# Moving the second half of each FFN hidden product from VectorE to GpSimd, with a new semaphore for the first half

A Trainium2 kernel in raw Bass, reviewed for correctness before it was run.

## The reference

~~~python
import jax, jax.numpy as jnp
from jax import lax
import numpy as np
D_MODEL = 1024
BATCH = 1
SEQ = 512
DEPTH = 2
DEC_BATCH = 1
DEC_SEQ = 64
PAST_LEN = 128
CHUNK = 64
N_MIXERS = 2
N_POOL_LAYERS = (DEPTH + 1) // N_MIXERS
N_MLSTM_LAYERS = DEPTH // N_MIXERS
POOL_WINDOWS = (2, 4, 8, 16)
POOL_GROUPS = len(POOL_WINDOWS)
POOL_GROUP_WIDTH = D_MODEL // POOL_GROUPS
POOL_HIST = max(POOL_WINDOWS) - 1
MLSTM_HEADS = 4
MLSTM_DQK = D_MODEL // (2 * MLSTM_HEADS)
MLSTM_DV = D_MODEL // MLSTM_HEADS
MLSTM_QK = MLSTM_HEADS * MLSTM_DQK
MLSTM_V = MLSTM_HEADS * MLSTM_DV
MLSTM_IN = 2 * MLSTM_QK + 2 * MLSTM_V + 2 * MLSTM_HEADS
D_FF = 2816
EPS = 1e-6
kernel_name = 'pool_mlstm_macaron_stream_step'
def _rmsnorm(x, g):
    x32 = x.astype(jnp.float32)
    y = x32 * lax.rsqrt(jnp.mean(x32 * x32, axis=-1, keepdims=True) + EPS) * g.astype(jnp.float32)
    return y.astype(x.dtype)
def _swiglu(u, w_in, w_out):
    h = u @ w_in
    a, b = h[..., :D_FF], h[..., D_FF:]
    return (jax.nn.silu(a) * b) @ w_out
def _pool_mixer(u, hist, pos0, w_pool, b_pool, scale):
    B, S, _ = u.shape
    ext = jnp.concatenate([hist.astype(u.dtype), u], axis=1)
    ext32 = ext.astype(jnp.float32)
    csum = jnp.pad(jnp.cumsum(ext32, axis=1), ((0, 0), (1, 0), (0, 0)))
    pos = pos0 + jnp.arange(S)
    hi = csum[:, POOL_HIST + 1:POOL_HIST + 1 + S]
    means = []
    for g, w in enumerate(POOL_WINDOWS):
        c = slice(g * POOL_GROUP_WIDTH, (g + 1) * POOL_GROUP_WIDTH)
        lo = csum[:, POOL_HIST + 1 - w:POOL_HIST + 1 - w + S, c]
        cnt = jnp.minimum(pos + 1, w).astype(jnp.float32)
        means.append((hi[..., c] - lo) / cnt[None, :, None])
    d = jnp.concatenate(means, axis=-1) - ext32[:, POOL_HIST:]
    d = d.reshape(B, S, POOL_GROUPS, POOL_GROUP_WIDTH)
    y = jnp.einsum('bsgc,gce->bsge', d, w_pool.astype(jnp.float32)).reshape(B, S, D_MODEL)
    y = (y + b_pool.astype(jnp.float32)) * scale.astype(jnp.float32)
    return y.astype(u.dtype), ext[:, -POOL_HIST:]
def _mlstm_cell(q, k, v, log_i, log_f, C0, n0, m0):
    B, S, H, _ = q.shape
    L = min(CHUNK, S)
    NC = S // L
    def blocks(a):
        a = a.reshape((B, NC, L, H) + a.shape[3:])
        return jnp.moveaxis(a, (1, 3), (0, 2))
    causal = jnp.tril(jnp.ones((L, L), dtype=bool))
    def step(carry, xs):
        C, n, m = carry
        qc, kc, vc, ic, fc = xs
        b = jnp.cumsum(fc, axis=-1)
        log_d = jnp.where(causal, b[..., :, None] - b[..., None, :] + ic[..., None, :], -jnp.inf)
        log_state = b + m[..., None]
        m_t = jnp.maximum(jnp.max(log_d, axis=-1), log_state)
        w_intra = jnp.exp(log_d - m_t[..., None])
        w_state = jnp.exp(log_state - m_t)
        s = jnp.einsum('bhtd,bhsd->bhts', qc, kc) * w_intra
        num = jnp.einsum('bhts,bhsv->bhtv', s, vc) + w_state[..., None] * jnp.einsum('bhvd,bhtd->bhtv', C, qc)
        den = jnp.sum(s, axis=-1) + w_state * jnp.einsum('bhd,bhtd->bht', n, qc)
        h = num / jnp.maximum(jnp.abs(den), jnp.exp(-m_t))[..., None]
        m_new = m_t[..., -1]
        w_carry = jnp.exp(b[..., -1] + m - m_new)
        w_write = jnp.exp(b[..., -1:] - b + ic - m_new[..., None])
        C_new = w_carry[..., None, None] * C + jnp.einsum('bhsv,bhsd->bhvd', vc * w_write[..., None], kc)
        n_new = w_carry[..., None] * n + jnp.einsum('bhs,bhsd->bhd', w_write, kc)
        return (C_new, n_new, m_new), h
    init = (C0.astype(jnp.float32), n0.astype(jnp.float32), m0.astype(jnp.float32))
    xs = (blocks(q), blocks(k), blocks(v), blocks(log_i), blocks(log_f))
    (C, n, m), h = lax.scan(step, init, xs)
    h = jnp.moveaxis(h, (0, 2), (1, 3)).reshape(B, S, H, MLSTM_DV)
    return h, (C, n, m)
def _mlstm_mixer(u, C0, n0, m0, w_in, b_i, b_f, g_norm, w_out):
    B, S, _ = u.shape
    p = u @ w_in
    o0 = 2 * MLSTM_QK + MLSTM_V
    g0 = o0 + MLSTM_V
    q = p[..., :MLSTM_QK].astype(jnp.float32).reshape(B, S, MLSTM_HEADS, MLSTM_DQK) * (MLSTM_DQK ** -0.5)
    k = p[..., MLSTM_QK:2 * MLSTM_QK].astype(jnp.float32).reshape(B, S, MLSTM_HEADS, MLSTM_DQK)
    v = p[..., 2 * MLSTM_QK:o0].astype(jnp.float32).reshape(B, S, MLSTM_HEADS, MLSTM_DV)
    o = p[..., o0:g0].astype(jnp.float32)
    log_i = p[..., g0:g0 + MLSTM_HEADS].astype(jnp.float32) + b_i.astype(jnp.float32)
    log_f = jax.nn.log_sigmoid(p[..., g0 + MLSTM_HEADS:].astype(jnp.float32) + b_f.astype(jnp.float32))
    h, state = _mlstm_cell(q, k, v, log_i, log_f, C0, n0, m0)
    h = h * lax.rsqrt(jnp.mean(h * h, axis=-1, keepdims=True) + EPS)
    h = h.reshape(B, S, MLSTM_V) * g_norm.astype(jnp.float32)
    y = (jax.nn.sigmoid(o) * h).astype(u.dtype) @ w_out
    return y, state
def _trunk(x, pool_hist, mC, mn, mm, pos0, norm_ffn1, ffn1_w_in, ffn1_w_out, norm_mix, pool_w, pool_b,
           pool_scale, mlstm_w_in, mlstm_b_i, mlstm_b_f, mlstm_norm, mlstm_w_out, norm_ffn2, ffn2_w_in,
           ffn2_w_out, norm_final):
    pool_new, C_new, n_new, m_new = [], [], [], []
    for i in range(DEPTH):
        j = i // N_MIXERS
        x = x + 0.5 * _swiglu(_rmsnorm(x, norm_ffn1[i]), ffn1_w_in[i], ffn1_w_out[i])
        u = _rmsnorm(x, norm_mix[i])
        if i % N_MIXERS == 0:
            y, hist = _pool_mixer(u, pool_hist[j], pos0, pool_w[j], pool_b[j], pool_scale[j])
            pool_new.append(hist.astype(pool_hist.dtype))
        else:
            y, (C, n, m) = _mlstm_mixer(u, mC[j], mn[j], mm[j], mlstm_w_in[j], mlstm_b_i[j], mlstm_b_f[j],
                                        mlstm_norm[j], mlstm_w_out[j])
            C_new.append(C.astype(mC.dtype))
            n_new.append(n.astype(mn.dtype))
            m_new.append(m.astype(mm.dtype))
        x = x + y
        x = x + 0.5 * _swiglu(_rmsnorm(x, norm_ffn2[i]), ffn2_w_in[i], ffn2_w_out[i])
    return _rmsnorm(x, norm_final), jnp.stack(pool_new), jnp.stack(C_new), jnp.stack(n_new), jnp.stack(m_new)
def setup_inputs(seed: int = 0) -> dict:
    key = jax.random.key(seed)
    ks = jax.random.split(key, 24)
    f32 = jnp.float32
    def nrm(k, shape, scale):
        return jax.random.normal(k, shape, f32) * scale
    b_f = jnp.broadcast_to(jnp.linspace(3.0, 6.0, MLSTM_HEADS, dtype=f32), (N_MLSTM_LAYERS, MLSTM_HEADS))
    return {
        'x_prompt': nrm(ks[0], (BATCH, SEQ, D_MODEL), 1.0),
        'x_sample': nrm(ks[1], (DEC_BATCH, DEC_SEQ, D_MODEL), 1.0),
        'state_pool': nrm(ks[2], (N_POOL_LAYERS, DEC_BATCH, POOL_HIST, D_MODEL), 1.0),
        'state_mlstm_C': nrm(ks[3], (N_MLSTM_LAYERS, DEC_BATCH, MLSTM_HEADS, MLSTM_DV, MLSTM_DQK), 0.1),
        'state_mlstm_n': nrm(ks[4], (N_MLSTM_LAYERS, DEC_BATCH, MLSTM_HEADS, MLSTM_DQK), 0.1),
        'state_mlstm_m': nrm(ks[5], (N_MLSTM_LAYERS, DEC_BATCH, MLSTM_HEADS), 0.5),
        'norm_ffn1': 1.0 + nrm(ks[6], (DEPTH, D_MODEL), 0.05),
        'ffn1_w_in': nrm(ks[7], (DEPTH, D_MODEL, 2 * D_FF), D_MODEL ** -0.5),
        'ffn1_w_out': nrm(ks[8], (DEPTH, D_FF, D_MODEL), D_FF ** -0.5),
        'norm_mix': 1.0 + nrm(ks[9], (DEPTH, D_MODEL), 0.05),
        'pool_w': nrm(ks[10], (N_POOL_LAYERS, POOL_GROUPS, POOL_GROUP_WIDTH, POOL_GROUP_WIDTH), POOL_GROUP_WIDTH ** -0.5),
        'pool_b': nrm(ks[11], (N_POOL_LAYERS, D_MODEL), 0.02),
        'pool_scale': 1.0 + nrm(ks[12], (N_POOL_LAYERS, D_MODEL), 0.1),
        'mlstm_w_in': nrm(ks[13], (N_MLSTM_LAYERS, D_MODEL, MLSTM_IN), D_MODEL ** -0.5),
        'mlstm_b_i': nrm(ks[14], (N_MLSTM_LAYERS, MLSTM_HEADS), 0.1),
        'mlstm_b_f': b_f + nrm(ks[15], (N_MLSTM_LAYERS, MLSTM_HEADS), 0.1),
        'mlstm_norm': 1.0 + nrm(ks[16], (N_MLSTM_LAYERS, MLSTM_V), 0.05),
        'mlstm_w_out': nrm(ks[17], (N_MLSTM_LAYERS, MLSTM_V, D_MODEL), MLSTM_V ** -0.5),
        'norm_ffn2': 1.0 + nrm(ks[18], (DEPTH, D_MODEL), 0.05),
        'ffn2_w_in': nrm(ks[19], (DEPTH, D_MODEL, 2 * D_FF), D_MODEL ** -0.5),
        'ffn2_w_out': nrm(ks[20], (DEPTH, D_FF, D_MODEL), D_FF ** -0.5),
        'norm_final': 1.0 + nrm(ks[21], (D_MODEL,), 0.05),
    }
def reference(x_prompt, x_sample, state_pool, state_mlstm_C, state_mlstm_n, state_mlstm_m, norm_ffn1,
              ffn1_w_in, ffn1_w_out, norm_mix, pool_w, pool_b, pool_scale, mlstm_w_in, mlstm_b_i, mlstm_b_f,
              mlstm_norm, mlstm_w_out, norm_ffn2, ffn2_w_in, ffn2_w_out, norm_final):
    weights = (norm_ffn1, ffn1_w_in, ffn1_w_out, norm_mix, pool_w, pool_b, pool_scale, mlstm_w_in, mlstm_b_i,
               mlstm_b_f, mlstm_norm, mlstm_w_out, norm_ffn2, ffn2_w_in, ffn2_w_out, norm_final)
    B = x_prompt.shape[0]
    zero_pool = jnp.zeros((N_POOL_LAYERS, B, POOL_HIST, D_MODEL), state_pool.dtype)
    zero_C = jnp.zeros((N_MLSTM_LAYERS, B, MLSTM_HEADS, MLSTM_DV, MLSTM_DQK), state_mlstm_C.dtype)
    zero_n = jnp.zeros((N_MLSTM_LAYERS, B, MLSTM_HEADS, MLSTM_DQK), state_mlstm_n.dtype)
    zero_m = jnp.zeros((N_MLSTM_LAYERS, B, MLSTM_HEADS), state_mlstm_m.dtype)
    y_prompt, pool_p, C_p, n_p, m_p = _trunk(x_prompt, zero_pool, zero_C, zero_n, zero_m, 0, *weights)
    y_sample, pool_s, C_s, n_s, m_s = _trunk(x_sample, state_pool, state_mlstm_C, state_mlstm_n,
                                             state_mlstm_m, PAST_LEN, *weights)
    return (y_prompt, y_sample, pool_p, C_p, n_p, m_p, pool_s, C_s, n_s, m_s)
_drawn_inputs = setup_inputs
def setup_inputs(seed=0):
    import zlib
    import numpy as np
    out = dict(_drawn_inputs(seed))
    spreads = {}
    factors = {'state_mlstm_n': 8.0, 'state_mlstm_m': 8.0, 'mlstm_norm': 3.12}
    for name, (base, spread) in spreads.items():
        noise = np.random.default_rng([zlib.crc32(name.encode()), seed]).standard_normal(out[name].shape)
        drawn = base * np.exp(spread * noise) if base else spread * noise
        out[name] = __import__('jax').numpy.asarray(drawn.astype(out[name].dtype))
    for name, factor in factors.items():
        out[name] = (out[name] * factor).astype(out[name].dtype)
    return out
~~~

## The kernel before

This version passed the check below.

Parts that the change does not touch are left out, as marked.

~~~python
import concourse.bass as bass
from concourse import mybir
P = 128
D_MODEL = 1024
DT = D_MODEL // P
KP = DT // 2
SEQ, DEC_SEQ = 512, 64
TOK = SEQ + DEC_SEQ
HALF = TOK // 2
D_FF = 2816
FT = D_FF // P
PAIRS = FT // 2
HIST = 15
GROUPS = 4
U_STRIDE = (TOK + HIST + 15) // 16 * 16
IN, NEXT, START, LAST, BAND = 0, 128, 128 + HIST, 128 + 2 * HIST, 128 + 2 * HIST + DEC_SEQ
HEADS = 4
DV = 256
C_ROW = (HEADS * (DV + 1) * 4 + 31) // 32 * 32
CH = 128
NB = SEQ // CH + 1
EPS = 1e-6
N_PROJ = 3 * DT
ENTRY = 4 * P
RING = 8
OUT_UNIT = (6, 5)
PIECES = ("nB11", "T1", "nB21", "nB22", "nT3", "T2", "nT4")
MOVING = {"M1": "nB11", "M2": "nB21", "M3": "nB22", "M4": "nT4", "M5": "T1", "M6": "T2", "M7": "nT3"}
# ... lines 29 to 40 left out
COLD, WARM = product_orders()
def order_of(f, ph):
    return COLD if f < 2 and ph == 0 else WARM
ROOT_AT = (6, 6, 4, 4)
TURN_ROOT_AT = ((8, 9, 10, 11), (8, 9, 10, 11), (5, 6, 7, 8), (5, 6, 7, 8))
PARTS = ((0, 2), (2, 4), (4, 7))
# ... lines 47 to 99 left out
AT, KEYS, PLACE, LEAVES, RAW_AFTER, SLOT, TURN = unit_tables()
U_POOL, U_M, U_MOUT, U_END = AT["pool", 0], AT["gates",], AT["mout", 0], len(KEYS)
def encoder_step(nc, a):
    F32, F32R = mybir.dt.float32, mybir.dt.float32r
    ALU, ACT = mybir.AluOpType, mybir.ActivationFunctionType
# ... lines 105 to 134 left out
    rows_at = region(4 * TOK * 4)
    tmp = sb("tmp", [P, 2, TOK], at=rows_at)
    sumsq, sq = sb("sumsq", [P, TOK], at=rows_at + 2 * TOK * 4), sb("sq", [P, TOK], at=rows_at + 3 * TOK * 4)
    side_at = region(7 * HALF * 4)
# ... lines 139 to 142 left out
    s2_buf = [side[:, 3 + s, :] for s in range(2)]
    up_buf = [side[:, 5 + s, :] for s in range(2)]
    hall = region(2 * PAIRS * TOK * 4)
    hall_end = hall + 2 * PAIRS * TOK * 4
# ... lines 147 to 197 left out
    assert sq8_at + DT * TOK * 4 <= hall_end
    diag = sb("diag", [P, NB, P], at=hall)
    assert GROUPS * BAND <= 2 * TOK
    row = [sb(f"row{n}", [4, TOK], at=rows_at + n * TOK * 4) for n in range(4)]
    r_a, r_f, r_e, r_m = row
    ps = nc.alloc_psum_tensor("ps", [P, 8, 512], F32)
    def pair(b):
        return ps[:, b:b + 2, 0:HALF]
    def halves(ap):
        return ap.rearrange("p (h n) -> p h n", h=2)
    def f32(ap):
        return ap.bitcast(F32)
    def p_bank(n):
        return ps[:, n % 3, 0:HALF]
    def r_bank(n):
        return ps[:, 3 + n % 2, 0:HALF]
    def q_bank(f, ph, n):
        return ps[:, 2 if n == 1 and order_of(f.i, ph) is COLD else 5, 0:HALF]
    def out_bank(j):
        return 4 + 2 * (j % 2)
    sem = nc.alloc_semaphore
    raw_landed = [sem(f"raw_landed{s}") for s in range(2)]
    a12_landed, a22_landed = [sem(f"a12_landed{s}") for s in range(2)], sem("a22_landed")
    a11_landed = [sem(f"a11_landed{s}") for s in range(2)]
    a21_landed = [sem(f"a21_landed{s}") for s in range(2)]
    s1_summed = [sem(f"s1_summed{s}") for s in range(2)]
    s3_summed = [sem(f"s3_summed{s}") for s in range(2)]
    s4_summed = [sem(f"s4_summed{s}") for s in range(2)]
    s2_summed = sem("s2_summed")
    hi_split, lo_split, unit_used = sem("hi_split"), sem("lo_split"), sem("unit_used")
    x_landed = [sem(f"x_landed{j}") for j in range(DT)]
    gains_landed, consts_landed = sem("gains_landed"), sem("consts_landed")
    ngains_made = sem("ngains_made")
    mean_made, consts_made = sem("mean_made"), sem("consts_made")
    x_ready, x_part, gate_halved = sem("x_ready"), sem("x_part"), sem("gate_halved")
    u_hi_ready, u_ready = sem("u_hi_ready"), sem("u_ready")
    negs_made = [sem("negs_even_made"), sem("negs_odd_made")]
    sums_made = [sem("sums_even_made"), sem("sums_odd_made")]
    u7_hi = [sem(f"u7_hi{p}") for p in range(3)]
    u7_made = [sem(f"u7_made{p}") for p in range(3)]
    s1_copied, s5_copied, s2_copied = sem("s1_copied"), sem("s5_copied"), sem("s2_copied")
    gate_first, gate_second, up_second = sem("gate_first"), sem("gate_second"), sem("up_second")
    gate_scaled, silu_done, h_made = sem("gate_scaled"), sem("silu_done"), sem("h_made")
    h_hi_ready, h_ready = sem("h_hi_ready"), sem("h_ready")
    sq_step, sumsq_ready = sem("sq_step"), sem("sumsq_ready")
    sq_last, sumsq_full, sq8_made = sem("sq_last"), sem("sumsq_full"), sem("sq8_made")
    hist_psum, hist_root, hist_rms = sem("hist_psum"), sem("hist_root"), sem("hist_rms")
    norm_psum, norm_root, rstd_ready = sem("norm_psum"), sem("norm_root"), sem("rstd_ready")
    diag_ready, spread, rstd_copied = sem("diag_ready"), sem("spread"), sem("rstd_copied")
    dve_order = sem("dve_order")
    stores = sem("stores")
    class Ffn:
        def __init__(self, i, norm, w_in, w_out):
            self.i, self.norm, self.w_in, self.w_out = i, norm, w_in, w_out
        def unit(self, ph, *what):
            return AT[(self.i, ph) + what]
        def pair(self, ph, n):
            return (self.i * 2 + ph) * PAIRS + n
    ffn_a = Ffn(0, 0, a["ffn1_in"][0], a["ffn1_out"][0])
    ffn_b = Ffn(1, 2, a["ffn2_in"][0], a["ffn2_out"][0])
    ffn_c = Ffn(2, 3, a["ffn1_in"][1], a["ffn1_out"][1])
    ffn_d = Ffn(3, 5, a["ffn2_in"][1], a["ffn2_out"][1])
    N_POOL, N_MIX, N_FINAL = 1, 4, 6
    N_POOL_OUT = 2
    SUM_TURN = {N_POOL: 1, 3: 2, N_MIX: 3, 5: 4, N_FINAL: 5}
    def even_stage(f, kp):
        if f is ffn_b and kp >= 2:
            return halves((xt if kp == 2 else sq)[:, :])
        return stage(f, kp)[:, 0:2, :]
    def stage(f, kp):
        if f is ffn_b:
            return side if kp % 2 else spare
        return side if f is ffn_c else stages[kp]
    hist_hi, hist_lo, bands_landed = sem("hist_hi"), sem("hist_lo"), sem("bands_landed")
    z_dve, z_act = sem("z_dve"), sem("z_act")
    state_step, state_made = sem("state_step"), sem("state_made")
    pool_psum, bias_added = sem("pool_psum"), sem("bias_added")
    pool_out_done, m_out_done, c_out_done = sem("pool_out_done"), sem("m_out_done"), sem("c_out_done")
    state_landed, sel_made = sem("state_landed"), sem("sel_made")
    proj_read = sem("proj_read")
    gate_abs, gate_exp, gate_log = sem("gate_abs"), sem("gate_exp"), sem("gate_log")
    rows_ready, enm_row = sem("rows_ready"), sem("enm_row")
    core_psum, dve_took, act_took = sem("core_psum"), sem("dve_took"), sem("act_took")
    ends_ready, factors_ready = sem("ends_ready"), sem("factors_ready")
    expo_ready, expo_done = sem("expo_ready"), sem("expo_done")
    q_factor, q_scaled = sem("q_factor"), sem("q_scaled")
    upd_psum, state_ready = sem("upd_psum"), sem("state_ready")
    out_psum, out_read = sem("out_psum"), sem("out_read")
    act_order, squares = sem("act_order"), sem("squares")
# ... lines 287 to 291 left out
    SAMPLE_COL = 39
# ... lines 293 to 303 left out
    AFTER_V = [[("cols", 0), ("mb", 0)], [("mb", 1), ("mb", 2)], [("mb", 3), ("vt", 0)],
               [("vt", 1), ("sk", 0)], [("vt", 2), ("sk", 1)], [("vt", 3), ("sk", 2)],
               [("vt", 4), ("vt", 5), ("sk", 3)], [("vt", 6), ("sk", 4)], [("vt", 7)]]
    ITEM_AT = [sum(map(len, AFTER_V[:t])) for t in range(10)]
    ALL_ITEMS = sum(AFTER_V, [])
# ... lines 309 to 311 left out
    IN_O = [(("vt", 7), ("upd", 0)), (("out", 0), ("upd", 1)), (("out", 1), ("upd", 2)),
            (("out", 2), ("upd", 3)), (("out", 3), ("upd", 4)), (("out", 4), None),
            (None, None), (None, None)]
    ROUNDS = [(0, 2, CH), (2, 4, CH), (4, 5, DEC_SEQ)]
    BEFORE_ROOT = [2, 4, 5]
# ... lines 317 to 319 left out
    with block as block:
        @block.sync
        def _(sp):
# ... lines 323 to 326 left out
            def load_a21(f, ph, n):
                g = f.pair(ph, n)
                if g >= 2:
                    sp.wait_ge(s2_summed, g - 1)
                sp.dma_start(raw_x[g % 2][:, :], f.w_in[ph * PAIRS + n, 2, :, :]).then_inc(a21_landed[g % 2], 16)
            def load_a11(f, ph, n):
                g = f.pair(ph, n)
                if g >= 2:
                    sp.wait_ge(lo_split, RAW_AFTER[f.unit(ph, "M1", n)] + 1)
                sp.dma_start(raw_y[g % 2][:, :], f.w_in[ph * PAIRS + n, 0, :, :]).then_inc(a11_landed[g % 2], 16)
            def load_a12(f, ph, n):
                u = f.unit(ph, "M2", n)
                if RAW_AFTER[u] >= 0:
                    sp.wait_ge(lo_split, RAW_AFTER[u] + 1)
                g = f.pair(ph, n)
                sp.dma_start(raw_a12[g % 2][:, :], f.w_in[ph * PAIRS + n, 1, :, :]).then_inc(a12_landed[g % 2], 16)
            def load_a22(f, ph, n):
# ... lines 344 to 413 left out
        def _(pool):
# ... lines 415 to 420 left out
            pool.memset(one_col[:, :], 1.0)
            pool.memset(ident[:, :], 0.0)
            pool.memset(dd[:, :, :], 0.0).then_inc(consts_made, 1)
            pool.wait_ge(consts_made, 1)
            pool.affine_select(out=ident[:, :], in_=ident[:, :], compare_op=ALU.not_equal, fill=1.0,
                               base=0, pattern=[[-1, P]], channel_multiplier=1).then_inc(consts_made, 1)
            steps = [0]
            def square(j, first, last, done=sumsq_ready):
                if first:
                    pool.tensor_tensor(sumsq[:, :], x[:, j, :], x[:, j, :], ALU.mult).then_inc(sq_step, 1)
                    steps[0] += 1
                    return
                pool.wait_ge(sq_step, steps[0])
                pool.tensor_tensor(sq[:, :], x[:, j, :], x[:, j, :], ALU.mult).then_inc(sq_step, 1)
                steps[0] += 1
                pool.wait_ge(sq_step, steps[0])
                add = pool.tensor_tensor(sumsq[:, :], sumsq[:, :], sq[:, :], ALU.add)
                if last:
                    add.then_inc(done, 1)
                else:
                    add.then_inc(sq_step, 1)
                    steps[0] += 1
            def squares_after(norm, tiles, count=DT):
                if tiles[0] == 0:
                    pool.wait_ge(norm_psum, norm)
                for j in tiles:
                    pool.wait_ge(x_ready, DT * norm + j + 1)
                    square(j, j == 0, j == count - 1)
            def add_s1(f, ph, n):
                g = f.pair(ph, n)
                pool.wait_ge(a21_landed[g % 2], 16 * (g // 2 + 1))
                pool.dma_start(raw_x[g % 2][:, :], f.w_in[ph * PAIRS + n, 3, :, :], accum_op=ALU.add) \
                    .then_inc(s1_summed[g % 2], 16)
            def add_s3(f, ph, n):
                g = f.pair(ph, n)
                pool.wait_ge(s2_summed, g + 1)
                pool.wait_ge(lo_split, f.unit(ph, "M1", n) + 1)
                pool.dma_start(raw_y[g % 2][:, :], f.w_in[ph * PAIRS + n, 2, :, :], accum_op=ALU.add) \
                    .then_inc(s3_summed[g % 2], 16)
            def add_s4(f, ph, n):
                g = f.pair(ph, n)
                pool.wait_ge(lo_split, f.unit(ph, "M6", n) + 1)
                pool.dma_start(raw_z[g % 2][:, :], f.w_in[ph * PAIRS + n, 1, :, :], accum_op=ALU.add) \
                    .then_inc(s4_summed[g % 2], 16)
            def add_rest(f, ph):
                add_s4(f, ph, 0)
                add_s1(f, ph, 2)
                add_s4(f, ph, 1)
                add_s1(f, ph, 3)
                for n in range(2, PAIRS):
                    add_s3(f, ph, n)
                    add_s4(f, ph, n)
                    if n + 2 < PAIRS:
                        add_s1(f, ph, n + 2)
            def add_s1_first(f, ph):
                add_s1(f, ph, 0)
                add_s1(f, ph, 1)
            def add_s3_first(f, ph):
                add_s3(f, ph, 0)
                add_s3(f, ph, 1)
            def add_phases(f, following=None):
                add_rest(f, 0)
                add_s1_first(f, 1)
                add_s3_first(f, 1)
                add_rest(f, 1)
                if following is not None:
                    add_s1_first(following, 0)
            add_s1_first(ffn_a, 0)
            add_s3_first(ffn_a, 0)
            add_phases(ffn_a, ffn_b)
            squares_after(1, range(DT - 1), DT - 1)
            add_s3_first(ffn_b, 0)
            pool.wait_ge(state_step, DT)
            pool.wait_ge(hist_rms, 1)
            for s in range(2):
                last = pool.tensor_tensor(state[:, s, :, :], state[:, s, :, :],
                                          rms_col[:, 4 + HIST * s:4 + HIST * (s + 1)].unsqueeze(1)
                                          .to_broadcast([P, DT, HIST]), ALU.mult)
            last.then_inc(state_made, 1)
            pool.wait_ge(state_made, 1)
            for s, name in enumerate(("pool_prompt", "pool_sample")):
                pool.dma_start(a[name], state[:, s, :, :]).then_inc(pool_out_done, 16)
            add_phases(ffn_b, ffn_c)
            squares_after(3, range(DT - 1))
            add_s3_first(ffn_c, 0)
            squares_after(3, (DT - 1,))
            add_phases(ffn_c)
            squares_after(4, range(DT))
            pool.wait_ge(norm_psum, N_MIX + 1)
            pool.memset(later[:, :], 0.0)
            pool.memset(sel[:, :, :], 0.0).then_inc(sel_made, 1)
            pool.wait_ge(sel_made, 1)
            pool.affine_select(out=sel[:, :, :], in_=sel[:, :, :], compare_op=ALU.not_equal, fill=1.0,
                               base=0, pattern=[[-1, HEADS], [0, P]], channel_multiplier=1) \
                .then_inc(sel_made, 1)
            pool.affine_select(out=later[:, :], in_=later[:, :], compare_op=ALU.is_ge, fill=1e30,
                               base=0, pattern=[[1, P]], channel_multiplier=-1)
            pool.memset(v_one[:, :, :, DV:DV + 1], 1.0).then_inc(sel_made, 1)
            for c in range(NB):
# ... lines 520 to 530 left out
            for j in range(N_POOL_OUT):
                pool.wait_ge(rstd_copied, 1)
                pool.tensor_tensor(x[:, j, :], tmp[:, j, :], rstd[:, :], ALU.mult).then_inc(out_pool, 1)
        @block.scalar
        def _(act):
# ... lines 536 to 612 left out
                act.activation(sq8[:, j, :], x[:, j, :], ACT.Square).then_inc(sq8_made, 1)
            def root(norm):
                act.wait_ge(norm_psum, norm + 1)
                act.activation(halves(rstd[:, :]), pair(6), ACT.Sqrt, bias=eps_col[:, :]) \
                    .then_inc(norm_root, 1)
            def last_square(norm):
                act.activation(warm[:, :], eps_col[:, :], ACT.Sqrt)
                act.wait_ge(x_ready, DT * (norm + 1))
                act.wait_ge(sumsq_ready, SUM_TURN[norm])
                act.activation(sq[:, :], x[:, DT - 1, :], ACT.Square).then_inc(sq_last, 1)
            def root_cols(norm, n):
                act.wait_ge(norm_psum, norm + 1)
                act.activation(rms_col[:, 0:n], ps[:, 6, 0:n], ACT.Sqrt, bias=eps_col[:, :])
                act.activation(rms_col[0:DEC_SEQ, SAMPLE_COL:SAMPLE_COL + 1],
                               ps[0:DEC_SEQ, 6, SAMPLE_COL:SAMPLE_COL + 1], ACT.Sqrt,
                               bias=eps_col[0:DEC_SEQ, :]).then_inc(norm_root, 1)
            def first_copy(f, ph, n):
                g = f.pair(ph, n)
                act.wait_ge(unit_used, f.unit(ph, "M1", n) + 1)
                if g >= 2:
                    act.wait_ge(gate_first, g - 1)
                if n == 1 and ph == 0:
                    act.wait_ge(x_ready, DT * f.norm + DT)
                elif n == 1:
                    act.wait_ge(x_part, DT * f.i + DT)
                act.activation(s1_buf[n % 2], p_bank(n), ACT.Copy).then_inc(s1_copied, 1)
            def second_copy(f, ph, n):
                g = f.pair(ph, n)
                act.wait_ge(unit_used, f.unit(ph, "M6", n) + 1)
                if g >= 2:
                    act.wait_ge(gate_second, g - 1)
                act.activation(s2_buf[n % 2], p_bank(n), ACT.Copy).then_inc(s2_copied, 1)
            def fifth_copy(f, ph, n):
                g = f.pair(ph, n)
                if ph == 0 and n == 1:
                    act.wait_ge(u7_made[1], KP * f.i + KP)
                act.wait_ge(unit_used, f.unit(ph, "M5", n) + 1)
                if g >= 2:
                    act.wait_ge(up_second, g - 1)
                act.activation(s5_buf[n % 2], r_bank(n), ACT.Copy).then_inc(s5_copied, 1)
            def silu(f, ph, n):
                act.wait_ge(gate_scaled, f.pair(ph, n) + 1)
                act.activation(tmp[:, n % 2, :], tmp[:, n % 2, :], ACT.Silu).then_inc(silu_done, 1)
            def h_high(f, ph, n):
                act.wait_ge(h_made, f.pair(ph, n) + 1)
                act.activation(h_hi[:, n, :], tmp[:, n % 2, :], ACT.Copy).then_inc(h_hi_ready, 1)
            def ffn_in(f, ph):
                cold = order_of(f.i, ph) is COLD
                for t, (prod, n) in enumerate(order_of(f.i, ph)):
                    u = f.unit(ph, prod, n)
                    if prod == "M1":
                        first_copy(f, ph, n)
                    elif prod == "M5":
                        fifth_copy(f, ph, n)
                    elif prod == "M6":
                        second_copy(f, ph, n)
                    if (prod, n) == ("M4", PAIRS - 1):
                        silu(f, ph, PAIRS - 1)
                        h_high(f, ph, PAIRS - 2)
                    if (prod, n) != ("M3", PAIRS - 1):
                        ahead(u)
                    if ph == 0 and t == ROOT_AT[f.i]:
                        root(f.norm)
                    if prod == "M5" and n >= 2:
                        h_high(f, ph, n - 2)
                    if prod == "M7" and n > cold:
                        silu(f, ph, n - 1)
                    elif prod == "M3" and n == 0 and cold:
                        silu(f, ph, 0)
                h_high(f, ph, PAIRS - 1)
            def pool_bias(j):
                act.wait_ge(u_ready, j + 1)
                if j < DT - 1:
                    act.wait_ge(sq_step, max(1, 2 * j))
                act.activation(x[:, j, :], x[:, j, :], ACT.Identity, bias=pool_bs[:, j:j + 1]) \
                    .then_inc(bias_added, 1)
            def ffn_out(f, ph, following=None, norm=None, dst=None, square=None):
                for j in range(DT):
                    ahead(f.unit(ph, "out", j, 0))
                    if square is not None and j == DT - 1:
                        last_square(square)
                    if following is not None or norm is not None:
                        act.wait_ge(x_ready, DT * (f.norm + 1) + j + 1)
                    if norm is not None:
                        u_high(j, norm, dst)
                        if norm == N_POOL and j >= 2:
                            pool_bias(j - 2)
                    elif following is not None:
                        if j % 2:
# ... lines 702 to 823 left out
            def item(kind, n, k):
                b = 4 + 2 * (k % 2)
                if kind == "mb":
                    act.wait_ge(core_psum, k + 1)
                    act.activation(halves(m_b[:, n, :]), pair(b), ACT.Copy).then_inc(act_took, 1)
                elif kind == "vt":
                    act.wait_ge(core_psum, k + 1)
# ... lines 831 to 855 left out
            def y_high(j):
                act.wait_ge(y_read, j + 1)
                act.activation(um_hi[:, j, 0:TOK], tmp[:, j % 2, :], ACT.Copy).then_inc(y_hi, 1)
            order = 0
            for j in range(DT):
# ... lines 861 to 863 left out
                elif middle:
                    c = middle[1]
                    _, L = block_cols(c)
# ... lines 867 to 925 left out
            for j in range(N_POOL_OUT):
                act.activation(tmp[:, j, :], x[:, j, :], ACT.Copy, scale=gains[:, N_FINAL, j:j + 1])
            root_cols(N_FINAL, 4)
            act.wait_ge(spread, 1)
            act.activation(halves(rstd[:, :]), pair(6), ACT.Copy).then_inc(rstd_copied, 1)
        @block.vector
        def _(dve):
# ... lines 933 to 1005 left out
            def rstd_part(norm, q):
                dve.wait_ge(norm_root, norm + 1)
                at = slice(q * (TOK // 4), (q + 1) * (TOK // 4))
                part = dve.reciprocal(rstd[:, at], rstd[:, at])
                if q == 3:
                    part.then_inc(rstd_ready, 1)
            def rstd_cols(norm, n):
                dve.wait_ge(norm_root, norm + 1)
                dve.reciprocal(rms_col[:, 0:n], rms_col[:, 0:n])
                dve.reciprocal(rms_col[0:DEC_SEQ, SAMPLE_COL:SAMPLE_COL + 1],
                               rms_col[0:DEC_SEQ, SAMPLE_COL:SAMPLE_COL + 1]).then_inc(rstd_ready, 1)
                dve.wait_ge(rstd_ready, norm + 1)
            def scaled(dst, bank):
                return dve.tensor_tensor(halves(dst), pair(bank), halves(rstd[:, :]), ALU.mult)
            def gate_one(f, ph, n):
                g = f.pair(ph, n)
                dve.wait_ge(unit_used, f.unit(ph, "M2", n) + 1)
                dve.wait_ge(s1_copied, g + 1)
                if g >= 2:
                    dve.wait_ge(h_ready, g - 1)
                dve.scalar_tensor_tensor(tmp[:, n % 2, 0:HALF], s1_buf[n % 2], -1.0, q_bank(f, ph, n), ALU.mult, ALU.subtract) \
                    .then_inc(gate_first, 1)
            def gate_two(f, ph, n):
                g = f.pair(ph, n)
                dve.wait_ge(unit_used, f.unit(ph, "M3", n) + 1)
                dve.scalar_tensor_tensor(tmp[:, n % 2, HALF:TOK], s2_buf[n % 2], -1.0, r_bank(n),
                                         ALU.mult, ALU.subtract).then_inc(gate_second, 1)
                dve.wait_ge(gate_second, g + 1)
                dve.wait_ge(gate_first, g + 1)
                if ph == 0 and n == 0:
                    dve.wait_ge(rstd_ready, f.norm + 1)
                dve.tensor_tensor(tmp[:, n % 2, :], tmp[:, n % 2, :], rstd[:, :], ALU.mult) \
                    .then_inc(gate_scaled, 1)
            def up_two(f, ph, n):
                dve.wait_ge(unit_used, f.unit(ph, "M7", n) + 1)
                dve.tensor_tensor(up_buf[n % 2], s5_buf[n % 2], p_bank(n), ALU.add).then_inc(up_second, 1)
            def h_mul(f, ph, n):
                g = f.pair(ph, n)
                dve.wait_ge(silu_done, g + 1)
                dve.scalar_tensor_tensor(tmp[:, n % 2, :], tmp[:, n % 2, :], 0.5, rstd[:, :], ALU.mult, ALU.mult) \
                    .then_inc(gate_halved, 1)
                dve.wait_ge(gate_halved, g + 1)
                dve.wait_ge(unit_used, f.unit(ph, "M4", n) + 1)
                dve.wait_ge(up_second, g + 1)
                dve.tensor_tensor(tmp[:, n % 2, 0:HALF], tmp[:, n % 2, 0:HALF], p_bank(n), ALU.mult)
                dve.tensor_tensor(tmp[:, n % 2, HALF:TOK], tmp[:, n % 2, HALF:TOK], up_buf[n % 2], ALU.mult) \
                    .then_inc(h_made, 1)
            def h_low(f, ph, n):
                dve.wait_ge(h_hi_ready, f.pair(ph, n) + 1)
                dve.tensor_tensor(h_lo[:, n, :], tmp[:, n % 2, :], f32(h_hi[:, n, :]), ALU.subtract) \
                    .then_inc(h_ready, 1)
            def ffn_in(f, ph):
                for t, (prod, n) in enumerate(order_of(f.i, ph)):
                    u = f.unit(ph, prod, n)
                    if prod == "M1" and n >= 2 + (order_of(f.i, ph) is COLD):
                        h_mul(f, ph, n - 2)
                    elif prod == "M5" and n == 2 and order_of(f.i, ph) is COLD:
                        h_mul(f, ph, 0)
                    elif prod == "M2":
                        gate_one(f, ph, n)
                    elif prod == "M7":
                        up_two(f, ph, n)
                    if ph == 0 and t in TURN_ROOT_AT[f.i]:
                        rstd_part(f.norm, TURN_ROOT_AT[f.i].index(t))
                    if prod == "M3":
                        gate_two(f, ph, n)
                    elif prod == "M4" and n:
                        if n == PAIRS - 1:
                            h_mul(f, ph, n - 1)
                        h_low(f, ph, n - 1)
                    if (prod, n) != ("M3", PAIRS - 2) and (n < PAIRS - 1 or prod in ("M1", "M5", "M7")):
                        ahead(u)
                h_mul(f, ph, PAIRS - 1)
                ahead(f.unit(ph, "M4", PAIRS - 1))
                h_low(f, ph, PAIRS - 1)
            def ffn_out(f, ph, following=None, norm=None, tiles=None, count=0, square=None):
                for j in range(DT):
                    ahead(f.unit(ph, "out", j, 0))
                    dve.wait_ge(unit_used, f.unit(ph, "out", j, 1) + 1)
                    if j and ph:
                        dve.wait_ge(x_ready, DT * (f.norm + 1) + j)
                    elif j:
                        dve.wait_ge(x_part, DT * f.i + j)
                    dve.tensor_tensor(halves(x[:, j, :]), halves(x[:, j, :]), pair(out_bank(j)), ALU.add) \
                        .then_inc(x_ready if ph else x_part, 1)
                    if following is not None:
                        if j % 2:
                            sums_odd(following, j // 2)
                        else:
                            sums_even(following, j // 2)
                    if norm == N_POOL:
# ... lines 1097 to 1233 left out
            for g in range(1, 9):
                dve.wait_ge(unit_used, U_M + g + 1)
                b = 2 * (g % 2)
                if g <= 4:
                    dve.scalar_tensor_tensor(halves(q_t[:, g - 1, :]), pair(b), float(P) ** -0.5,
                                             halves(rstd[:, :]), ALU.mult, ALU.mult).then_inc(proj_read, 1)
                else:
# ... lines 1241 to 1300 left out
            def chunk(kind, c):
                _, L = block_cols(c)
# ... lines 1303 to 1339 left out
            def y_gate(j):
# ... lines 1341 to 1343 left out
                if j >= 2:
                    dve.wait_ge(y_lo, j - 1)
                dve.scalar_tensor_tensor(tmp[:, j % 2, 0:SEQ], ps[:, b, :], vecs[:, 2, j:j + 1],
                                         og[:, j, 0:SEQ], ALU.mult, ALU.mult)
                dve.scalar_tensor_tensor(tmp[:, j % 2, SEQ:TOK], ps[:, b + 1, 0:DEC_SEQ], vecs[:, 2, j:j + 1],
                                         og[:, j, SEQ:TOK], ALU.mult, ALU.mult).then_inc(y_read, 1)
            def y_low(j):
                dve.wait_ge(y_hi, j + 1)
                dve.tensor_tensor(um_lo[:, j, 0:TOK], tmp[:, j % 2, :], f32(um_hi[:, j, 0:TOK]), ALU.subtract) \
                    .then_inc(y_lo, 1)
            for j in range(DT):
# ... lines 1355 to 1378 left out
            for j in range(DT):
                dve.wait_ge(unit_used, U_MOUT + j + 1)
                dve.tensor_tensor(halves(x[:, j, :]), halves(x[:, j, :]),
                                  pair(out_bank(j) if j >= 2 else 2 * j), ALU.add).then_inc(x_ready, 1)
                if j < DT - 1:
                    ahead(U_MOUT + j)
# ... lines 1385 to 1397 left out
            sums_odd(ffn_d, KP - 1)
            u7_low(ffn_d, 3, 1)
            for kp in range(1, KP):
                u7_low(ffn_d, kp, 2)
            ahead(U_MOUT + DT - 1)
            ffn_in(ffn_d, 0)
            ffn_out(ffn_d, 0)
            ffn_in(ffn_d, 1)
            ffn_out(ffn_d, 1, square=N_FINAL)
            rstd_cols(N_FINAL, 4)
            for c in range(NB):
                _, L = block_cols(c)
                col = c if c < NB - 1 else SAMPLE_COL
                dve.tensor_scalar(diag[0:L, c, 0:L], ident[0:L, 0:L], rms_col[0:L, col:col + 1],
                                  float(D_MODEL), ALU.mult, ALU.mult).then_inc(diag_ready, 1)
            dve.wait_ge(rstd_copied, 1)
            for j in range(N_POOL_OUT, DT):
                dve.scalar_tensor_tensor(x[:, j, :], x[:, j, :], gains[:, N_FINAL, j:j + 1], rstd[:, :],
                                         ALU.mult, ALU.mult).then_inc(out_tile, 1)
        @block.tensor
        def _(pe):
            def passes(u, kk, m_h, m_l):
                w = slice(PLACE[u] + kk * P, PLACE[u] + (kk + 1) * P)
                return (w_hi[:, w], m_h), (w_hi[:, w], m_l), (w_lo[:, w], m_h)
            def block_mm(u, kk, k, bank, first, last):
                for p, (w, m) in enumerate(passes(u, kk, *k)):
                    for h in range(2):
                        mm = pe.matmul(ps[:, bank + h, 0:HALF], w, m[:, h * HALF:(h + 1) * HALF],
                                       start=first and p == 0, stop=last and p == 2)
                return mm
            def product_mm(f, ph, prod, n, kp):
                u = f.unit(ph, prod, n)
                dst = r_bank(n) if prod in ("M5", "M3") else q_bank(f, ph, n) if prod == "M2" else p_bank(n)
                piece = PIECES.index(MOVING[prod])
                for p, (w, m) in enumerate(passes(u, kp, u7[:, kp, 0, piece, :], u7[:, kp, 1, piece, :])):
                    mm = pe.matmul(dst, w, m, start=prod in ("M1", "M2", "M5") and kp == 0 and p == 0,
                                   stop=kp == KP - 1 and p == 2,
                                   skip_group_check=prod in ("M3", "M4", "M6", "M7"))
                if kp == KP - 1:
                    mm.then_inc(unit_used, 1)
            def product_waits(f, ph, prod, n):
                g = f.pair(ph, n)
                pe.wait_ge(lo_split, f.unit(ph, prod, n) + 1)
                if prod == "M1" and g >= 3:
                    pe.wait_ge(h_made, g - 2 if n >= 3 else g - n)
                if prod == "M1" and n == 2 and order_of(f.i, ph) is COLD:
                    pe.wait_ge(gate_first, g)
                elif prod == "M5" and g >= 2:
                    pe.wait_ge(gate_second, g - 1 if n >= 2 else g - n)
                    if n == 1 and ph == 0:
                        pe.wait_ge(x_ready, DT * f.norm + DT - 1)
                    elif n == 1:
                        pe.wait_ge(x_part, DT * f.i + DT - 1)
                elif prod == "M2" and g and not (n == 1 and order_of(f.i, ph) is COLD):
                    pe.wait_ge(gate_first, g)
                elif prod == "M6":
                    pe.wait_ge(s1_copied, g + 1)
                elif prod == "M7":
                    pe.wait_ge(s2_copied, g + 1)
                elif prod == "M4":
                    pe.wait_ge(up_second, g + 1)
                elif prod == "M3":
                    pe.wait_ge(s5_copied, g + 1)
            def norm(n):
                pe.wait_ge(sumsq_ready, SUM_TURN[n])
                for h in range(2):
                    mm = pe.matmul(ps[:, 6 + h, 0:HALF], mean_w[:, :], sumsq[:, h * HALF:(h + 1) * HALF],
                                   start=True, stop=True)
                mm.then_inc(norm_psum, 1)
            def norm_tiles(f, turns):
                for i in turns:
                    j = (0, 2, 4, 6, 1, 3, 5, 7)[i] if f is ffn_a else i
                    pe.wait_ge(sq8_made, DT * f.i + i + 1)
                    for h in range(2):
                        mm = pe.matmul(ps[:, 6 + h, 0:HALF], mean_w[:, :], sq8[:, j, h * HALF:(h + 1) * HALF],
                                       start=i == 0, stop=i == DT - 1, skip_group_check=True)
                    if i == DT - 1:
                        mm.then_inc(norm_psum, 1)
            def ffn_in(f, ph):
                order = order_of(f.i, ph)
                groups = [order[t:t + 1] for t in range(len(order))]
                if order is COLD:
                    groups = [order[0:2], order[2:4], order[4:6], order[6:8]] + groups[8:]
                elif ph == 0:
                    groups = [order[0:4]] + groups[4:]
                needs = {"M1": 0, "M5": 0, "M2": 1, "M3": 1, "M6": 2, "M7": 2, "M4": 2}
                seen, t = set(), 0
                for products in groups:
                    if ph == 0 and t == ROOT_AT[f.i]:
# ... lines 1487 to 1502 left out
            def ffn_out(f, ph):
                base = f.pair(ph, 0)
                for j in range(DT):
                    if j == 0:
# ... lines 1507 to 1787 left out
def kernel(x_prompt, x_sample, state_pool, state_mlstm_C, state_mlstm_n, state_mlstm_m, norm_ffn1,
# ... lines 1789 to 1829 left out
    for name, v in ins.items():
        arrays["in_" + name] = np.ascontiguousarray(v)
        aps[name] = nc.dram_tensor("in_" + name, v.shape, mybir.dt.from_np(v.dtype), kind="ExternalInput").ap()
    for name, shape in outs.items():
        aps[name] = nc.dram_tensor("out_" + name, shape, mybir.dt.float32, kind="ExternalOutput").ap()
# ... lines 1835 to 1848 left out
~~~

## The change

Each pair's hidden product `tmp * up` is made in two halves, and both were VectorE work. The first half reads PSUM and stays on VectorE. The second half reads only SBUF (`tmp` and `up_buf`), so it moves to GpSimd, which mostly issues accumulating DMAs in this phase. `h_first` now reports the VectorE half and frees the PSUM bank for the next `M1`. `h_made` reports the GpSimd half, and ScalarE waits for both before it rounds the product into `h_hi`.

~~~diff
--- before.py
+++ after.py
@@ -238,8 +238,9 @@
     s1_copied, s5_copied, s2_copied = sem("s1_copied"), sem("s5_copied"), sem("s2_copied")
     gate_first, gate_second, up_second = sem("gate_first"), sem("gate_second"), sem("up_second")
     gate_scaled, silu_done, h_made = sem("gate_scaled"), sem("silu_done"), sem("h_made")
     h_hi_ready, h_ready = sem("h_hi_ready"), sem("h_ready")
+    h_first = sem("h_first")
     sq_step, sumsq_ready = sem("sq_step"), sem("sumsq_ready")
     sq_last, sumsq_full, sq8_made = sem("sq_last"), sem("sumsq_full"), sem("sq8_made")
     hist_psum, hist_root, hist_rms = sem("hist_psum"), sem("hist_root"), sem("hist_rms")
     norm_psum, norm_root, rstd_ready = sem("norm_psum"), sem("norm_root"), sem("rstd_ready")
@@ -461,18 +462,27 @@
                 g = f.pair(ph, n)
                 pool.wait_ge(lo_split, f.unit(ph, "M6", n) + 1)
                 pool.dma_start(raw_z[g % 2][:, :], f.w_in[ph * PAIRS + n, 1, :, :], accum_op=ALU.add) \
                     .then_inc(s4_summed[g % 2], 16)
+            def h_second(f, ph, n):
+                g = f.pair(ph, n)
+                pool.wait_ge(gate_halved, g + 1)
+                pool.wait_ge(up_second, g + 1)
+                pool.tensor_tensor(tmp[:, n % 2, HALF:TOK], tmp[:, n % 2, HALF:TOK], up_buf[n % 2], ALU.mult) \
+                    .then_inc(h_made, 1)
             def add_rest(f, ph):
                 add_s4(f, ph, 0)
                 add_s1(f, ph, 2)
                 add_s4(f, ph, 1)
                 add_s1(f, ph, 3)
                 for n in range(2, PAIRS):
                     add_s3(f, ph, n)
+                    h_second(f, ph, n - 2)
                     add_s4(f, ph, n)
                     if n + 2 < PAIRS:
                         add_s1(f, ph, n + 2)
+                h_second(f, ph, PAIRS - 2)
+                h_second(f, ph, PAIRS - 1)
             def add_s1_first(f, ph):
                 add_s1(f, ph, 0)
                 add_s1(f, ph, 1)
             def add_s3_first(f, ph):
@@ -653,8 +663,9 @@
             def silu(f, ph, n):
                 act.wait_ge(gate_scaled, f.pair(ph, n) + 1)
                 act.activation(tmp[:, n % 2, :], tmp[:, n % 2, :], ACT.Silu).then_inc(silu_done, 1)
             def h_high(f, ph, n):
+                act.wait_ge(h_first, f.pair(ph, n) + 1)
                 act.wait_ge(h_made, f.pair(ph, n) + 1)
                 act.activation(h_hi[:, n, :], tmp[:, n % 2, :], ACT.Copy).then_inc(h_hi_ready, 1)
             def ffn_in(f, ph):
                 cold = order_of(f.i, ph) is COLD
@@ -1046,11 +1057,10 @@
                     .then_inc(gate_halved, 1)
                 dve.wait_ge(gate_halved, g + 1)
                 dve.wait_ge(unit_used, f.unit(ph, "M4", n) + 1)
                 dve.wait_ge(up_second, g + 1)
-                dve.tensor_tensor(tmp[:, n % 2, 0:HALF], tmp[:, n % 2, 0:HALF], p_bank(n), ALU.mult)
-                dve.tensor_tensor(tmp[:, n % 2, HALF:TOK], tmp[:, n % 2, HALF:TOK], up_buf[n % 2], ALU.mult) \
-                    .then_inc(h_made, 1)
+                dve.tensor_tensor(tmp[:, n % 2, 0:HALF], tmp[:, n % 2, 0:HALF], p_bank(n), ALU.mult) \
+                    .then_inc(h_first, 1)
             def h_low(f, ph, n):
                 dve.wait_ge(h_hi_ready, f.pair(ph, n) + 1)
                 dve.tensor_tensor(h_lo[:, n, :], tmp[:, n % 2, :], f32(h_hi[:, n, :]), ALU.subtract) \
                     .then_inc(h_ready, 1)
@@ -1438,9 +1448,9 @@
             def product_waits(f, ph, prod, n):
                 g = f.pair(ph, n)
                 pe.wait_ge(lo_split, f.unit(ph, prod, n) + 1)
                 if prod == "M1" and g >= 3:
-                    pe.wait_ge(h_made, g - 2 if n >= 3 else g - n)
+                    pe.wait_ge(h_first, g - 2 if n >= 3 else g - n)
                 if prod == "M1" and n == 2 and order_of(f.i, ph) is COLD:
                     pe.wait_ge(gate_first, g)
                 elif prod == "M5" and g >= 2:
                     pe.wait_ge(gate_second, g - 1 if n >= 2 else g - n)
~~~

## The check

The check is the build for the chip, then a run in the instruction-level simulator with its race detector on. The run must end, and the outputs must be finite and agree with the reference within bounds. The ways it can end:

A. it passes
B. a data race: two accesses to the same memory (SBUF, PSUM or DRAM) that nothing orders, a PSUM bank conflict among them
C. a semaphore race: a wait that different increments can meet, or an increment or clear that is not ordered with a wait and can change what the wait sees
D. deadlock or hang: instructions wait on each other for ever, whether the build finds the cycle, the simulator stops, or the run times out
E. NaN or inf turns up in an output or on the way
F. wrong values: finite, but they differ from the reference by more than the check allows
G. a read of memory that was never written or still holds another tile's data, or an access out of bounds
H. the build refuses the kernel: no space, an operand or instruction that the hardware rules do not allow, or a check of the builder such as low-precision accumulation
I. the chip stops the program with an error

## The review, before the run

**Engine legality.** The moved half touches only `tmp[:, n % 2, HALF:TOK]` and `up_buf`, both SBUF. The Trainium skill's GPSIMD page forbids PSUM to this engine, and no PSUM operand moved. fp32 multiply, same shapes as before. Safe.

**`tmp`, second half.** VectorE's scaling increments `gate_halved`, and Pool waits `gate_halved, g + 1`. ScalarE's `h_high` waits on `h_first` and `h_made`. `h_low` follows through `h_hi_ready`, and the next writer of the slot follows `h_ready, g - 1`. Ordered.

**PSUM `p_bank(n)`.** Only VectorE reads it in the product. `M1` now waits `h_first` with the old counts (`g - 2`, or `g - n`). Safe.

**`up_buf`.** `up_two(n)` and the read of pair n-2 no longer stand on one engine. It is safe if `h_low(n-2)`, run at M4(n-1), precedes M7(n) on VectorE. `gate_one(n)` needs that `h_low`, so M4(n-1) precedes M2(n). M7(n) very probably follows. Across phases, the closing `h_low(PAIRS - 1)` covers it.

**Counts.** Pool issues `h_second` for 0..8 inside the loop, then 9 and 10. That is 11 per phase, in order, matching `g + 1`. `h_first`, `h_made` and `gate_halved` are each incremented only by compute instructions of one engine, so no semaphore race shows. One more semaphore should fit.

**Pool's place in the dependency graph.** This deserves the least trust. Pool is in order, and `h_second(f, ph, n - 2)` now stands before `add_s4(f, ph, n)`. S4 of pair n therefore cannot be summed until VectorE's `h_mul(n-2)`, which runs at M1(n) (at M5(2) for `n = 2` in the `COLD` order), has incremented `gate_halved`. That in turn needs `silu(n-2)`, which ScalarE runs at M7(n-1) (at M3(0) for `n = 2` in the `COLD` order) after that step's `ahead(u)`.

`ahead(u)` splits weights for later units. `RING = 8` entries of `4 * P` and units of `KP = 4` tiles suggest that unit u+8 is split when u leaves. Splitting M3(n) must wait for S4(n). So M3(n)-8 must lie after M7(n-1) on ScalarE, and at or after M1(n) on VectorE.

The order tables are not shown, but the code constrains them:
- For n >= 2, M7(n) precedes M5(n+1), because ScalarE's `silu(n-1)` must precede `h_high(n-1)`.
- M4(n) follows M1(n+1), because `h_mul(n-1)` must precede `h_low(n-1)`.
- Warm M3(0) is at index 8 or later, because `rstd_part` ends there.

This fits a steady order of M1(n), M5(n), M4(n-1), M3(n-1), M2(n), M6(n), M7(n). M3(n) is then about M1(n)+10 and its split falls at M1(n)+2. The steady trips survive.

The tail is different, since no pair 11 separates M7(10) from M3(10). With 77 products, M4(10) is 76 and M3(10) is 75. In that order M1(10) is followed by M5, M4(9), M3(9), M2, M6, M7, M3 and M4, so it is 68 and M7(9) is 67. Unit 75 is then split in `ahead(67)`:
- ScalarE blocks in `ahead(M7(9))` on `s4_summed` for pair 10, ahead of `silu(8)`.
- VectorE blocks at the same step, ahead of `h_mul(8)` at M1(10).
- Pool is in `h_second(8)`, waiting on `gate_halved` for pair 8, and has not issued `add_s4(10)`.

That is a closed cycle. Before the change, `add_s4(10)` needed only `lo_split` of M6(10), so the tail ran. A look-ahead of seven, or M2(9) placed after M1(10), would break the cycle. Neither can be excluded from the lines shown.

**Other Pool delays.** `add_s1_first(f, 1)` now waits for `h_second(10)`. Sixteen out units separate the phases, so the split that needs it comes after VectorE's last `h_mul`. Safe.

**Numerics.** Same fp32 products, no new rounding. No unwritten reads.

Chances: A 0.37, B 0.07, C 0.01, D 0.51, E 0.005, F 0.01, G 0.01, H 0.01, I 0.005.

Forecast: D.

## The result

The version deadlocked.

~~~text
DeadlockException: Deadlock detected!
simulate(): machine quiescent with 31 timeline(s) still parked — deadlock:
  core 0 I-11633: parked on DeviceAcquire { device: Engine { engine: PE, component: WAIT_STAGE }, role: OTHER, parts: DeviceParts { mask: 65535, mode: 0 } }
  core 0 I-11633: parked on SemWait { wait: SyncWait { sync_type: semaphore, id: 147, ant_name: Some("s1_copied"), wait_mode: sem_ge_imm, wait_value: Some(11), wait_reg: None }, receive_overhead_ns: 29 }
  core 0 I-11634: parked on DeviceAcquire { device: Engine { engine: PE, component: WAIT_STAGE }, role: OTHER, parts: DeviceParts { mask: 65535, mode: 0 } }
  core 0 I-11635: parked on DeviceAcquire { device: Engine { engine: PE, component: WAIT_STAGE }, role: OTHER, parts: DeviceParts { mask: 65535, mode: 0 } }
  core 0 I-11636: parked on DeviceAcquire { device: Engine { engine: PE, component: WAIT_STAGE }, role: OTHER, parts: DeviceParts { mask: 65535, mode: 0 } }
  core 0 I-11637: parked on DeviceAcquire { device: Engine { engine: PE, component: WAIT_STAGE }, role: OTHER, parts: DeviceParts { mask: 65535, mode: 0 } }
  core 0 I-11638: parked on DeviceAcquire { device: Engine { engine: PE, component: WAIT_STAGE }, role: OTHER, parts: DeviceParts { mask: 65535, mode: 0 } }
  core 0 I-11639: parked on DeviceAcquire { device: Engine { engine: PE, component: WAIT_STAGE }, role: OTHER, parts: DeviceParts { mask: 65535, mode: 0 } }
  core 0 I-11640: parked on DeviceAcquire { device: Engine { engine: PE, component: WAIT_STAGE }, role: OTHER, parts: DeviceParts { mask: 65535, mode: 0 } }
  core 0 I-1293: parked on SemWait { wait: SyncWait { sync_type: semaphore, id: 134, ant_name: Some("gate_halved"), wait_mode: sem_ge_imm, wait_value: Some(9), wait_reg: None }, receive_overhead_ns: 8 }
  core 0 I-220: parked on SemWait { wait: SyncWait { sync_type: semaphore, id: 117, ant_name: Some("lo_split"), wait_mode: sem_ge_imm, wait_value: Some(77), wait_reg: None }, receive_overhead_ns: 0 }
  core 0 I-2686: parked on SemWait { wait: SyncWait { sync_type: semaphore, id: 113, ant_name: Some("s4_summed0"), wait_mode: sem_ge_imm, wait_value: Some(96), wait_reg: None }, receive_overhead_ns: 4 }
  core 0 I-6712: parked on SemWait {
~~~

## The repair

A later version passed the same check. Against the failing version:

~~~diff
--- before.py
+++ after.py
@@ -470,22 +470,24 @@
                 pool.tensor_tensor(tmp[:, n % 2, HALF:TOK], tmp[:, n % 2, HALF:TOK], up_buf[n % 2], ALU.mult) \
                     .then_inc(h_made, 1)
             def add_rest(f, ph):
                 add_s4(f, ph, 0)
                 add_s1(f, ph, 2)
                 add_s4(f, ph, 1)
                 add_s1(f, ph, 3)
                 for n in range(2, PAIRS):
                     add_s3(f, ph, n)
-                    h_second(f, ph, n - 2)
+                    if n >= 3:
+                        h_second(f, ph, n - 3)
                     add_s4(f, ph, n)
                     if n + 2 < PAIRS:
                         add_s1(f, ph, n + 2)
+                h_second(f, ph, PAIRS - 3)
                 h_second(f, ph, PAIRS - 2)
                 h_second(f, ph, PAIRS - 1)
             def add_s1_first(f, ph):
                 add_s1(f, ph, 0)
                 add_s1(f, ph, 1)
             def add_s3_first(f, ph):
                 add_s3(f, ph, 0)
                 add_s3(f, ph, 1)
             def add_phases(f, following=None):
~~~

## Which parts matter

Each of these was run through the same check:

- only the part of the repair at lines 479 to 479 (from `h_second(f, ph, n - 2)`) of the failing version: deadlocked, as before
- only the part of the repair at lines 483 to 483 (from `h_second(f, ph, PAIRS - 2)`) of the failing version: deadlocked, as before

## Why

The fault is the place of one line in `add_rest`. In trip `n` of the loop, `h_second(f, ph, n - 2)` stands before `add_s4(f, ph, n)`. Pool runs its instructions in order, so the sum S4 of pair `n` cannot be issued until VectorE has scaled the hidden tile of pair `n - 2`.

The numbers in the message place the stall in the first phase of `ffn_a`, near its end.

- **Pool.** It waits for `gate_halved` to reach 9. `h_second` waits for `g + 1`, so `g` is 8, and the loop reaches that pair in its last trip, `n = 10`. `add_s4(f, ph, 10)` stands behind it, unissued.
- **The S4 wait.** I-2686 waits for `s4_summed0` to reach 96. Pairs 0, 2, 4, 6, 8 and 10 each add 16 to slot 0, so 96 is the sixth sum, that of pair 10. It is the very DMA that Pool has not issued.
- **PE.** It waits for `s1_copied` to reach 11, which `product_waits` asks for at M6 of pair 10. In the code this follows the wait `lo_split, f.unit(ph, prod, n) + 1`, which has therefore been met. That is the same condition that `add_s4` of pair 10 carries. Its own wait would pass, so only `h_second(8)` holds it back.

The cycle closes through ScalarE and VectorE. `first_copy` of pair 10 opens ScalarE's M1(10) step and has not happened, so ScalarE stands no later than that copy. `silu(8)` comes at M7(9), after that step's `ahead(u)`. VectorE's `h_mul(8)` comes at M1(10), waits for `silu_done` 9 and then increments `gate_halved` to 9.

A look-ahead wait for S4 of pair 10 in front of either step keeps `gate_halved` at 8. Pool then never reaches `add_s4(10)`. Before the change, `add_s4(10)` waited only for `lo_split`, and that version passed.

The repair has two active places, and both are needed.

- **The loop line.** It becomes `h_second(f, ph, n - 3)` under `if n >= 3`. In the last trip, Pool then needs `gate_halved` 8 before `add_s4(10)`. The failing run had already met that value in trip 9.
- **The tail line.** `h_second(f, ph, PAIRS - 3)` performs pair 8 after `add_s4(10)`.

The loop line alone deadlocked. By the code, the second half of pair 8 is then never multiplied. Pool goes on to `h_second(9)` and waits for `gate_halved` 10. VectorE's `h_low(8)` precedes `h_mul(9)` and waits for `h_high(8)`, which waits for an `h_made` of 9. The ninth increment would now be that of `h_second(9)` itself, so this is a new cycle.

The tail line alone also deadlocked. It leaves `h_second(8)` in front of `add_s4(10)`, so the first cycle stands. It would also multiply the second half of pair 8 twice.

Together they move the dependency of `add_s4(n)` from pair `n - 2` back to pair `n - 3` and keep eleven increments of `h_made` per phase. This is a cure, not a silenced check. The diff holds no unrelated lines.

The evidence leaves some points open. The body of `ahead` and the order tables are left out. The message names no engine but PE, and the wait of I-6712 is cut off. I-1293 is taken as Pool's because the other printed wait on `gate_halved` stands on VectorE behind VectorE's own increment. The rising instruction numbers suggest that I-2686 is ScalarE, since it and I-6712 lie, in that order, between Pool's I-1293 and PE's I-11633, and the code has the ScalarE and VectorE blocks, in that order, between those two. The exact step in which each engine parked is inferred. The `lo_split` 77 wait of I-220 looks like a load held up by the same stall.

## On a chip

It should hang a chip as well. The waits of the cycle are ordinary semaphore waits on Pool, ScalarE and VectorE, which run their own streams in order, and the Trainium skill's page on debugging hangs lists an unsatisfiable set of semaphore waits first among the causes. This rests on the code and that page; no chip run is shown.

## The review in hindsight

The review was right in letter and in cause. The deciding step was to read Pool's stream as a chain: "S4 of pair n therefore cannot be summed until VectorE's `h_mul(n-2)`", and then to treat the tail apart from the steady trips. It named the pair (`h_second(8)` ahead of `add_s4(10)`), and the values 9 and 96 in the message agree.

It has one real flaw. It rebuilt the product order as a steady one, leaning on "Warm M3(0) is at index 8 or later". The stall came in phase 0 of `ffn_a`, for which the printed line `return COLD if f < 2 and ph == 0 else WARM` selects the other order. The review never said which order the first phase uses. Its account of the tail survived, since the waits in the message fit it, but the step indices such as 67 and 75 remain inferred.

Its statement that VectorE blocks in `ahead` at the same step is not confirmed either. The cycle also closes if VectorE merely waits for `silu_done`.

## What to carry to other kernels

When work moves to an engine that already feeds others, list everything that stands behind the new wait in that engine's stream, and ask whether the awaited event needs any of it. Trace the last trips separately: here a distance of two pairs stalled at the final pair, while three, with the matching extra call after the loop, passed. When a loop's lag changes, move the tail calls with it and count the increments per phase, since either half of this repair alone still deadlocked.
